# A change to a kernel

A Trainium2 kernel in Tile. Each change is traced through the code before it is run; then its result is given, and at the end why.

## The inputs

From the reference program:

~~~python
D_MODEL = 2048
BATCH = 1
SEQ = 256
DEPTH = 1
GRID_W = 64
CTX_LEN = 256
N_MIXERS = 2
S5_GROUP = 16
S5_GROUPS = D_MODEL // S5_GROUP
S5_STATE = 64
S5_DT_MIN = 0.001
S5_DT_MAX = 0.1
HG_HEADS = 16
HG_DK = D_MODEL // HG_HEADS
HG_DV = D_MODEL // HG_HEADS
HG_CHUNK = 32
MLP_HIDDEN = 4 * D_MODEL
NORM_EPS = 1e-6
DEPTH_2 = 2
CONV_DIM = D_MODEL // 2
CONV_GROUPS = 8
CONV_GROUP_DIM = CONV_DIM // CONV_GROUPS
CONV_WIDTH = 31
CONV_PAD = (CONV_WIDTH - 1) // 2
SGU_DIM = D_MODEL // 2
SGU_HEADS = 8
SGU_HEAD_DIM = SGU_DIM // SGU_HEADS
CHUNK = 128
IN_DIM = 2 * CONV_DIM + 2 * SGU_DIM
MIX_DIM = CONV_DIM + SGU_DIM
FNET_GROUPS = 8
FNET_GROUP_DIM = D_MODEL // FNET_GROUPS
D_FF = ((8 * D_MODEL + 3 * 256 - 1) // (3 * 256)) * 256
N_EVEN = (DEPTH_2 + 1) // 2
N_ODD = DEPTH_2 // 2
RMS_EPS = 1e-6
LN_EPS = 1e-5
_first_inputs = second_inputs
_narrow_inputs = second_inputs
_drawn_inputs = setup_inputs
def setup_inputs(seed=0):
    out = dict(first_inputs(seed))
    for name, value in second_inputs(seed + 1).items():
        if name != "x":
            out[name + "_2"] = value
    return out
def setup_inputs(seed=0):
    import zlib
    import numpy as np
    out = dict(_drawn_inputs(seed))
    spreads = {}
    factors = {}
    for name, (base, spread) in spreads.items():
        noise = np.random.default_rng([zlib.crc32(name.encode()), seed]).standard_normal(out[name].shape)
        drawn = base * np.exp(spread * noise) if base else spread * noise
        out[name] = __import__('jax').numpy.asarray(drawn.astype(out[name].dtype))
    for name, factor in factors.items():
        out[name] = (out[name] * factor).astype(out[name].dtype)
    return out
~~~

## The kernel

This version passes the check below. Parts that the changes do not touch are left out, as marked.

~~~python
import math
from contextlib import ExitStack
import numpy as np
import concourse.bacc as bacc
import concourse.bass as bass
import concourse.tile as tile
from concourse import mybir
from concourse.bass_utils import run_bass_kernel_spmd
F32 = mybir.dt.float32
F32R = mybir.dt.float32r
I32 = mybir.dt.int32
AF = mybir.ActivationFunctionType
ALU = mybir.AluOpType
PSUM = bass.MemoryType.PSUM
P = 128
D = 2048
KT = 16
T = 256
G = 128
NB = 4
GB = 32
L = 8
NC_ = 32
EPS = 1e-6
LN_EPS = 1e-5
MAGIC = 12582912.0
# ... lines 27 to 37 stand in the diff
PARTS = (2, 2, 1, 1)
DPOOL = "BCEG"
ORDER = "m0:1 e0:4 c0 m0 e0 m1:1 s0 e1:4 m1 e1 m2 e2+z0:4 s1 m3 e2+z0 e3+z1:4 s2 e3+z1 s3 z2 z3"
class K:
    def __init__(self, ctx, tc, aps):
        self.ctx, self.tc, self.nc, self.a = ctx, tc, tc.nc, aps
        nc = self.nc
        self.ctx_head = ctx
        self.cp = ctx.enter_context(tc.tile_pool(name="cp", bufs=1))
        self.psp = None
        self.ident = self.cp.tile([P, P], F32, name="ident")
        nc.sync.dma_start(self.ident, aps["ident"])
        self.ones = self.cp.tile([P, P], F32, name="ones")
        nc.gpsimd.memset(self.ones, 1.0)
        self.n = 0
    def ps(self, tag="ps"):
        self.n += 1
        return self.psp.tile([P, 512], F32, tag=tag, bufs=self.bufs[tag], name=f"{tag}{self.n}")
    def psum(self, ctx, name, bufs):
        self.psp = ctx.enter_context(self.tc.tile_pool(name=name, bufs=1, space=PSUM))
        self.bufs = bufs
    def transpose(self, out, in_):
        self.nc.tensor.transpose(out, in_, self.ident[: in_.shape[0], : in_.shape[0]])
# ... lines 61 to 67 left out
def accurate_exp(nc, tmp, out, z):
    n, r, zc, s = tmp(0), tmp(1), tmp(2), tmp(3).bitcast(I32)
# ... lines 70 to 78 left out
def accurate_sincos(nc, tmp, sn, cs, z):
    k, r, m, q = (tmp(i) for i in range(4))
# ... lines 81 to 99 left out
def rstd_of(nc, pool, out, ssq, n, eps, shape, nm):
    v = pool.tile(shape, F32, tag=f"rv{nm}", name=f"rv{nm}")
    t = pool.tile(shape, F32, tag=f"rt{nm}", name=f"rt{nm}")
# ... lines 103 to 108 left out
def cmul(eng, tmp, out, a, b):
    ar, ai = a
    eng.tensor_tensor(tmp[:, :, 0, :], ai, b[:, :, 1, :], op=ALU.mult)
    eng.tensor_tensor(tmp[:, :, 1, :], ai, b[:, :, 0, :], op=ALU.mult)
    eng.tensor_tensor(out[:, :, 0, :], ar, b[:, :, 0, :], op=ALU.mult)
    eng.tensor_tensor(out[:, :, 1, :], ar, b[:, :, 1, :], op=ALU.mult)
    eng.tensor_tensor(out[:, :, 0, :], out[:, :, 0, :], tmp[:, :, 0, :], op=ALU.subtract)
    eng.tensor_tensor(out[:, :, 1, :], out[:, :, 1, :], tmp[:, :, 1, :], op=ALU.add)
def head(k, raw, ctx):
    nc, tc, a = k.nc, k.tc, k.a
    V, Pl, S, TE = nc.vector, nc.gpsimd, nc.scalar, nc.tensor
    hq = k.ctx_head.enter_context(tc.tile_pool(name="hq", bufs=1))
    b3 = k.ctx_head.enter_context(tc.tile_pool(name="b3", bufs=3, reuse_waits="tile"))
# ... lines 122 to 128 stand in the diff
    st = hp.tile([P, KT, 32], F32, name="st")
    rs = hp.tile([P, 2, NC_], F32, name="rs")
    lam = hp.tile([P, 2, G], F32, name="lam")
    sh = [P, G]
    with ExitStack() as bx:
        b1, b2 = (bx.enter_context(tc.tile_pool(name=f"b{n}", bufs=n, reuse_waits="tile")) for n in (1, 2))
        pools = b1, b2, b3
        PW = b2.tile([P, 8, 2, G], F32, tag="EL", name="PW", bufs=3)
        lr, li = PW[:, 1, 0], PW[:, 1, 1]
        sp = b2.tile([P, 3, GB, 16], F32, tag="C", name="sp").rearrange("p a b c -> p (a b c)").rearrange("p (n g) -> p n g", g=G)
        ldt, zr, zi, er, sn, cs = (sp[:, i] for i in range(6))
        for d in range(2):
            v = a["s5_log_dt"][d]
            nc.sync.dma_start(ldt[64 * d : 64 * d + 64], bass.AP(v.tensor, v.offset, [[0, 64], [1, G]]))
        nc.scalar.dma_start(lam, a["s5_a"])
        cc = b1.tile([P, 2, KT], F32, name="cc")
        nc.scalar.dma_start(cc, a["cond"])
        dc = b1.tile([P, GB], F32, name="dc")
        V.memset(dc, 0.0)
        V.memset(st, 0.0)
        V.memset(PW[:, 0, 0, :], 1.0)
        V.memset(PW[:, 0, 1, :], 0.0)
        S.activation(st[:, :, 0:2].rearrange("p k r -> p r k"), cc, AF.Silu)
        tok = k.tok = k.cp.tile([P, 2 * P + 24], F32, name="tok")
        nc.scalar.dma_start(tok, a["tok"])
        ssq = [k.ps() for _ in range(2)]
        for b in range(NB):
            for i in range(2):
                u = uT[b][:, i]
                nc.sync.dma_start(u, a["xu"][:, b, i])
                sq = b3.tile([P, 2, 4, L * 16], F32, tag="X", name=f"xq{b}_{i}", bufs=XBUFS).rearrange("p a b c -> p (a b c)")
                S.activation(sq, u.rearrange("p g c -> p (g c)"), AF.Square)
                for h in range(2):
                    TE.matmul(ssq[i], lhsT=tok[:, 0:P], rhs=sq[:, 512 * h : 512 * h + 512],
                              start=(b + h == 0), stop=(b + h == NB))
        for q in range(4):
            nc.scalar.dma_start(dc[32 * q : 32 * q + 16, :], a["s5_d"][q])
        acc = {}
        first = mod_matmul(k, raw, 0, st, acc)
        for _ in range(8):
            next(first)
        def tmp(n):
            return sp[:, 6 + n]
        dt = ldt
        accurate_exp(nc, tmp, dt, ldt)
        are, aim = lam[:, 0], lam[:, 1]
        V.tensor_tensor(zr, are, dt, op=ALU.mult)
        V.tensor_tensor(zi, aim, dt, op=ALU.mult)
        accurate_exp(nc, tmp, er, zr)
        accurate_sincos(nc, tmp, sn, cs, zi)
        V.tensor_tensor(lr, er, cs, op=ALU.mult)
        V.tensor_tensor(li, er, sn, op=ALU.mult)
        rss = b1.tile([P, 2, NC_], F32, name="rss")
        for i in range(2):
            V.tensor_reduce(rss[:, i], ssq[i].rearrange("p (g c) -> p c g", c=NC_), op=ALU.add, axis=mybir.AxisListType.X)
        rstd_of(nc, b1, rs.rearrange("p s c -> p (s c)"), rss.rearrange("p s c -> p (s c)"), D, EPS, [P, 2 * NC_], "x")
        ptmp = b3.tile([P, 2, 4, G], F32, tag="Z", name="ptmp", bufs=ZBUFS).rearrange("p r a g -> p a r g")
        def times(out, n, a, b):
            cmul(V, ptmp[:, :n], out, tuple(t.unsqueeze(1).broadcast_to([P, n, G]) for t in a), b)
        for lo, n in ((1, 1), (2, 2), (4, 3)):
# ... lines 189 to 201 stand in the diff
            tmps = b3.tile([P, 2, 4, G], F32, tag="Z", name="tmps", bufs=ZBUFS)
            nr, den, rd, tt = (tmps[:, 0, i] for i in range(4))
            CF = tmps[:, 1, 0:2]
            V.tensor_scalar(nr, lr, -1.0, None, op0=ALU.add)
            V.tensor_tensor(den, are, are, op=ALU.mult)
            V.tensor_tensor(tt, aim, aim, op=ALU.mult)
            V.tensor_tensor(den, den, tt, op=ALU.add)
            V.reciprocal(rd, den)
            V.tensor_tensor(tt, rd, den, op=ALU.mult)
            V.tensor_scalar(tt, tt, -1.0, 2.0, op0=ALU.mult, op1=ALU.add)
            V.tensor_tensor(rd, rd, tt, op=ALU.mult)
# ... lines 213 to 215 left out
            V.tensor_tensor(CF[:, 0], den, rd, op=ALU.mult)
            V.tensor_tensor(den, li, are, op=ALU.mult)
            V.tensor_tensor(tt, nr, aim, op=ALU.mult)
            V.tensor_tensor(den, den, tt, op=ALU.subtract)
            V.tensor_tensor(CF[:, 1], den, rd, op=ALU.mult)
            for h in range(2):
                pc = b3.tile([P, 2, 4, G], F32, tag="Z", name=f"pc{h}", bufs=ZBUFS).rearrange("p r a g -> p a r g")
                times(pc, 4, (CF[:, 0], CF[:, 1]), PW[:, 4 * h : 4 * h + 4])
                for ri, sign in ((0, 1.0), (1, -1.0)):
                    S.mul(R[0:64, ri, 4 * h : 4 * h + 4], pc[0:64, :, ri], sign)
                    S.mul(R[64:128, ri, 4 - 4 * h : 8 - 4 * h], pc[64:128, ::-1, ri], sign)
            dl = b1.tile([P, 16], F32, name="dl")
# ... lines 228 to 230 left out
            shp = [P, GB, 16]
            V.tensor_tensor(dd, dl.unsqueeze(1).broadcast_to(shp), dc.unsqueeze(2).broadcast_to(shp), op=ALU.mult)
            for i in range(4):
                times(WP[:, i + 1 : i + 2, 0:2], 1, (WP[:, i, 0], WP[:, i, 1]), WP[:, i : i + 1, 0:2])
            S.copy(WP[:, :, 2, :], WP[:, :, 1, :])
            S.mul(WP[:, :, 1, :], WP[:, :, 1, :], -1.0)
            yield
        vecs = {}
        work = mod_vectors(k, raw, b3, st, vecs)
        ahead = (t for g in [first] + [mod_matmul(k, raw, b, st, acc) for b in range(1, NB)] for t in g)
        za = []
        bt = [s5_batch(k, pools, act, za, b, rs, uT[b], Q, R, WP, dd, bms, acc, ahead, work) for b in range(NB)]
        bt[0]["c"] = coefficients()
        for item in ORDER.split():
            names, n = (item.split(":") + ["99"])[:2]
            gens = [bt[int(t[1])][t[0]] for t in names.split("+")]
            for _ in range(int(n)):
                gens = [g for g in gens if not next(g, 1)]
        for _ in work:
            pass
    return za, vecs, act
def mod_vectors(k, raw, pool, st, vecs):
    nc = k.nc
    for v in (2, 4):
        ps = k.ps("ab")
        for kt in range(KT):
            for h in range(2):
                t = raw.tile([P, 1024], F32, tag="raw", name=f"wv{v}_{kt}_{h}")
                o = v // 2 * D + D + h * 1024
                nc.sync.dma_start(t, k.a["w_mod"][kt * P : (kt + 1) * P, o : o + 1024])
                for i in range(2):
                    s = 2 * h + i
                    nc.tensor.matmul(ps[32 * s : 32 * s + 32, :], lhsT=st[:, kt, :], rhs=t[:, i * 512 : (i + 1) * 512],
                                     start=(kt == 0), stop=(kt == KT - 1), tile_position=(0, 32 * s))
            if kt < KT - 1:
                yield
        vr = pool.tile([P, 4, P], F32, tag="W4", name=f"vv{v}").rearrange("p a b -> p (a b)")
        nc.scalar.copy(vr, ps)
        ps = k.ps("ab")
# ... lines 270 to 276 left out
        yield
class ModVectors:
# ... lines 279 to 284 left out
    def steps(self, raw, v):
        nc = self.k.nc
        for kt in range(KT):
            for h in range(2):
                t = raw.tile([P, 1024], F32, tag="raw", name=f"wv{v}_{kt}_{h}")
# ... lines 290 to 293 left out
                yield
# ... lines 295 to 298 left out
def mod_matmul(k, raw, b, st, acc):
    nc, a, TE = k.nc, k.a, k.nc.tensor
    parts = PARTS[b]
    n = 512 // parts
    for h in range(parts):
        ps = k.ps("ab")
        for kq in range(8):
            if parts == 1:
                ch = [raw.tile([P, 2, n], F32, tag="raw", name=f"wm{b}_{kq}_{v}") for v in range(2)]
            else:
                t = raw.tile([P, 2, 2, n], F32, tag="raw", name=f"wm{b}_{h}_{kq}")
# ... lines 310 to 313 left out
            for v in range(2):
                for par in range(2):
                    s = 2 * v + par
                    kt = kq * 2 + par
                    TE.matmul(ps[32 * s : 32 * s + 32, :n], lhsT=st[:, kt, :], rhs=ch[v][:, par, :],
                              start=(kt < 2), stop=(kt >= 14), tile_position=(0, 32 * s))
            if kq == 7:
                acc[b, h] = ps
            yield
def s5_batch(k, pools, act, za, b, rs, ub, Q, R, WP, dd, bms, acc, ahead, work):
    nc, a = k.nc, k.a
    b1, b2, b3 = pools
    V, Pl, S, TE = nc.vector, nc.gpsimd, nc.scalar, nc.tensor
# ... lines 327 to 361 stand in the diff
            vr = b3.tile([P, 4, P], F32, tag="W4", name=f"vr{b}_{h}").rearrange("p a b -> p (a b)")
            S.copy(vr[:, : nb * P], acc[b, h][:, : nb * P])
            ps = k.ps()
            for i in range(nb):
                k.transpose(ps[:, i * P : (i + 1) * P], vr[:, i * P : (i + 1) * P])
            vt = ps[:, : nb * P].rearrange("p (b s r) -> p b s r", b=nb, s=4)
            sm = b1.tile([P, 4, 2, 2], F32, tag="sm", name=f"sm{b}_{h}")[:, :nb]
            k0 = 4 * b + nb * h
            bm = k.bmod.rearrange("p (v k) -> p k v", v=6)[:, k0 : k0 + nb, 0:2]
            V.tensor_tensor(sm, vt[:, :, 0::2, 0:2], bm.unsqueeze(3).broadcast_to([P, nb, 2, 2]), op=ALU.add)
            V.tensor_tensor(sm, sm, vt[:, :, 1::2, 0:2], op=ALU.add)
            gn = k.g_mix_pre[:, k0 : k0 + nb].unsqueeze(2).broadcast_to([P, nb, 2])
            V.scalar_tensor_tensor(sm[:, :, 1, :], sm[:, :, 1, :], 1.0, gn, op0=ALU.add, op1=ALU.mult)
            smg = b1.tile([P, 8, 16], F32, tag="smg", name=f"smg{b}_{h}")[:, :, : 4 * nb]
            V.tensor_tensor(smg, sm.rearrange("p b v r -> p (b v r)").unsqueeze(1).broadcast_to([P, 8, 4 * nb]),
                            k.tok[:, P + 16 : P + 24].unsqueeze(2).broadcast_to([P, 8, 4 * nb]), op=ALU.mult)
            ps = k.ps()
            TE.matmul(ps[:, 0 : 32 * nb], lhsT=k.tok[:, P + 24 :], rhs=smg, start=True, stop=True)
            ab = b1.tile([P, 4, 4, 8], F32, tag="ab", name=f"ab{b}_{h}")[:, :, :nb]
            V.tensor_copy(ab.rearrange("p v b i -> p b i v"),
                          ps[:, 0 : 32 * nb].rearrange("p (i b v) -> p b i v", i=8, b=nb))
            for j in range(0, nb, 2):
                g0 = 8 * (nb * h + j)
                if b >= U_ACT:
                    for g in range(16):
                        for i, u in enumerate(us):
                            w, z = (ab[:, 2 * v + i, j + g // 8, g % 8].unsqueeze(1) for v in (1, 0))
                            S.activation(u[:, g0 + g], u[:, g0 + g], AF.Identity, scale=w, bias=z)
                    continue
                for i, u in enumerate(us):
                    uh = u[:, g0 : g0 + 16]
                    for v, op in ((1, ALU.mult), (0, ALU.add)):
                        V.tensor_tensor(uh, uh, ab[:, 2 * v + i, j : j + 2].rearrange("p b i -> p (b i)").unsqueeze(2)
                                        .broadcast_to([P, 16, NC_]), op=op)
            yield
    def inputs():
# ... lines 398 to 427 stand in the diff
    def scan():
        Ct = tl["C"] = b2.tile([P, 3, GB, 16], F32, tag="C", name=f"C{b}")
# ... lines 430 to 494 stand in the diff
                                  lhsT=bm[:, ri, 2 * q + d : 2 * q + d + 2, :].rearrange("p d h -> p (d h)"),
                                  rhs=Z[:, ri, q, c], start=(ri + d == 0), stop=False, tile_position=(0, 32 * q))
            for q in range(4):
                TE.matmul(pk[32 * q : 32 * q + 32, 112:128], lhsT=k.ident[:, 32 * q : 32 * q + 32], rhs=dd[:, gg // 4],
                          start=False, stop=True, tile_position=(0, 32 * q))
            Kp = b3.tile([P, 15, 16], F32, tag="Kp", name=f"Kp{b}_{s}", bufs=3)
            S.copy(Kp.rearrange("p s h -> p (s h)"), pk[:, 0:240])
            W4 = b3.tile([P, 4, P], F32, tag="W4", name=f"W4{b}_{s}")
            for q in range(4):
                v = Kp[32 * q : 32 * q + 16, 7:15, :]
                nc.scalar.dma_start(W4[:, q, :], bass.AP(v.tensor, v.offset, [v.ap[0], [-16, L], [1, P]]))
            SN = b3.tile([P, 2, 4, NC_], F32, tag="SN", name=f"SN{b}_{s}", bufs=3)
            gs = slice(gl, gl + 4)
            S.copy(SN[0:64].rearrange("p r g c -> p c r g"), EL[0:64, :, :, gs])
            S.copy(SN[64:128].rearrange("p r g c -> p c r g"), EL[64:128, ::-1, :, gs])
            wait.append((s, Z, W4, SN))
            if len(wait) > ZLAG:
                product(*wait.pop(0))
            for _ in range(int(WORK[b][s])):
                next(work, None)
            yield
        for w in wait:
            product(*w)
        pzs = [k.ps("py") for _ in range(2)]
        for jh, ps in enumerate(pzs):
            for j in range(4):
                k.transpose(ps[:, j * P : (j + 1) * P], zc[:, 4 * jh + j].rearrange("p i h -> p (i h)"))
        z = act.tile([P, 2, 4, T], F32R, tag=f"a{b}", name=f"z{b}")
        za.extend((z[:, 0, q], z[:, 1, q]) for q in range(4))
        for jh, ps in enumerate(pzs):
            pz = ps.rearrange("p (j q c) -> p j q c", j=4, q=4)
            zh, zl = (z[:, i].rearrange("p q (c j) -> p j q c", j=L)[:, 4 * jh : 4 * jh + 4] for i in range(2))
            S.copy(zh, pz)
            V.tensor_tensor(zl, pz, zh.bitcast(F32), op=ALU.subtract)
        yield
    return {"m": modulate(), "e": inputs(), "s": scan(), "z": outputs()}
class Dense:
# ... lines 532 to 534 left out
    def load(self, src, kc, wide):
# ... lines 536 to 539 left out
        t = self.raw.tile(sh, F32, tag="raw", name=f"wr{n}")
# ... lines 541 to 543 left out
        nc.scalar.copy(hi, t)
        self.low(n).tensor_tensor(lo, t, hi.bitcast(F32), op=ALU.subtract)
# ... lines 546 to 548 left out
    def chunks(self, src, nk, wide, pre):
        st = 1024 // wide
        for kc in range(0, nk, st):
# ... lines 552 to 556 left out
            for a in range(st):
                yield kc + a, hi[:, a], lo[:, a]
    def block(self, src, acts, pre=None, wide=512):
        k, nc = self.k, self.k.nc
        acc = [k.ps() for _ in range(wide // T)]
        nk = len(acts)
        for kt, hi, lo in self.chunks(src, nk, wide, pre):
            xh, xl = acts[kt]
            for nt in range(wide // P):
                o = acc[nt // 2][:, (nt % 2) * T : (nt % 2 + 1) * T]
                for i, (w, x) in enumerate(((hi, xh), (hi, xl), (lo, xh))):
# ... lines 568 to 571 left out
    def block_t(self, src, acts):
# ... lines 573 to 575 left out
        for kt, hi, lo in self.chunks(src, nk, 512, None):
            xh, xl = acts[kt]
            for tt in range(2):
                tk = slice(tt * P, (tt + 1) * P)
                for i, (w, x) in enumerate(((hi, xh), (lo, xh), (hi, xl))):
# ... lines 581 to 583 left out
def plain_src(nc, w, n0, k0=0):
    def f(kc, t):
        r = (k0 + kc) * P
        n = t.shape[1]
        nc.sync.dma_start(t, w[r : r + n * P, n0 : n0 + t.shape[2]].rearrange("(a p) n -> p a n", p=P))
    return f
def pieces(hl):
    h, l = hl
    return [(h[:, i, :], l[:, i, :]) for i in range(h.shape[1])]
class Norm:
# ... lines 594 to 597 left out
    def add(self, x, last=False):
        nc = self.k.nc
        n = x.shape[1]
        if self.n == 0:
            nc.scalar.activation(self.acc, x, AF.Square)
        else:
            sq = self.pool.tile([P, 4, T], F32, tag="ev2", name=f"nsq{self.name}_{self.n}")[:, :n]
            nc.scalar.activation(sq, x, AF.Square)
            if last:
                self.tail = sq
            else:
                dense_eng(nc, 'A').tensor_tensor(self.acc[:, :n], self.acc[:, :n], sq, op=ALU.add)
# ... lines 610 to 612 left out
    def tokens(self):
        k, nc = self.k, self.k.nc
        ps = k.ps()
        token_sums(nc, k, [[self.acc[:, 0]] + [self.tail[:, i] for i in range(self.tail.shape[1])]], [ps])
        out = self.pool.tile([P, 2], F32, tag="nrt", name=f"nrt{self.name}", bufs=2)
        rstd_of(nc, self.pool, out, ps[:, 0 : 2 * P : P], D, EPS, [P, 2], "n")
        return out
    def rows(self, rt):
        return spread(self.k, self.pool, rt, self.name)[:, 0:T]
def fold(nc, acc):
    e = dense_eng(nc, 'B')
    e.tensor_tensor(acc[:, 0:2], acc[:, 0:2], acc[:, 2:4], op=ALU.add)
    e.tensor_tensor(acc[:, 0], acc[:, 0], acc[:, 1], op=ALU.add)
def token_sums(nc, k, jobs, banks):
    nb = [2 * sum(len(j) for j in jobs[2 * b : 2 * b + 2]) for b in range(len(banks))]
    c = [0] * len(banks)
    for i in range(max(len(j) for j in jobs)):
        for j, tiles in enumerate(jobs):
# ... lines 631 to 636 left out
def spread(k, pool, r, nm):
    nc = k.nc
    n = r.shape[1]
    d = pool.tile([P, 4, P], F32, tag="sp", name=f"sp{nm}")
    nc.vector.tensor_tensor(d[:, :n], k.ident.unsqueeze(1).broadcast_to([P, n, P]),
                            r.unsqueeze(2).broadcast_to([P, n, P]), op=ALU.mult)
    ps = k.ps()
    nc.tensor.matmul(ps[:, : n * P], lhsT=k.ones, rhs=d[:, :n].rearrange("p a b -> p (a b)"), start=True, stop=True)
    return ps
def body(ctx, tc, aps):
    nc = tc.nc
    a = aps
    k = K(ctx, tc, aps)
    V, Pl, S, TE = nc.vector, nc.gpsimd, nc.scalar, nc.tensor
    hx = ExitStack()
    k.psum(hx, "psh", {"ps": 4, "py": 2, "ab": 2})
# ... lines 653 to 660 left out
    with hx:
        k.ctx_head = hx
        raw = hx.enter_context(tc.tile_pool(name="raw", bufs=4))
        with tc.block(schedule_with_timeline_sim=True):
            za, vecs, act = head(k, raw, ctx)
    k.psum(ctx, "psd", {"ps": 8})
    raw = ctx.enter_context(tc.tile_pool(name="raw2", bufs=6, reuse_waits="tile"))
    wp = ctx.enter_context(tc.tile_pool(name="wp", bufs=3, reuse_waits="tile"))
    mp = ctx.enter_context(tc.tile_pool(name="mp", bufs=1, reuse_waits="tile"))
    hid = ctx.enter_context(tc.tile_pool(name="hid", bufs=7, reuse_waits="tile"))
# ... lines 671 to 676 left out
    def scaled(hl, i, g):
        h, l = hl[i]
        S.activation(h, xT[:, i], AF.Copy, scale=g[:, i : i + 1])
        V.scalar_tensor_tensor(l, xT[:, i], g[:, i : i + 1], h.bitcast(F32), op0=ALU.mult, op1=ALU.subtract)
# ... lines 681 to 683 left out
    def halves(src, acts, first=0, cut=True):
        for j in range(first, 4):
            if j < 3 or not cut:
                for h, p in enumerate(dn.block(src(512 * j), acts)):
                    yield 4 * j + 2 * h, p
            else:
                for h in range(2):
                    yield 12 + 2 * h, dn.block(src(1536 + 256 * h), acts, wide=256)[0]
    gt1, sc2 = vecs[2], vecs[4]
    sh2, gt2 = (mp.tile([P, KT], F32, name=n) for n in ("sh2", "gt2"))
    V.tensor_tensor(gt1, gt1, g_mix_post, op=ALU.mult)
    V.scalar_tensor_tensor(sc2, sc2, 1.0, g_mlp_pre, op0=ALU.add, op1=ALU.mult)
    gs1 = mp.tile([P, KT], F32, name="gs1")
    V.tensor_tensor(gs1, gt1, sc2, op=ALU.mult)
    s_x = mp.tile([P, 4, T], F32, tag="ev2", name="s_x")
    x_ssq = mp.tile([P, 2], F32, name="x_ssq")
    def stream_sums():
        S.activation(s_x, xT[:, 0:4], AF.Square)
        for i in range(4, KT, 4):
            sq = mp.tile([P, 4, T], F32, tag="ev", name=f"xsq{i}", bufs=2)
            S.activation(sq, xT[:, i : i + 4], AF.Square)
            dense_eng(nc, 'C').tensor_tensor(s_x, s_x, sq, op=ALU.add)
        fold(nc, s_x)
        ps = k.ps()
# ... lines 708 to 726 left out
    def glu_out(i, n, pg, pa, k0):
        last = k0 + n == KT
        sg = mp.tile([P, 4, T], F32, tag="ev", name=f"sg{k0}", bufs=2)
# ... lines 730 to 732 left out
        for h, p in enumerate(pg):
            S.activation(sg[:, 2 * h : 2 * h + 2], bank(p), AF.Sigmoid)
        xg = [mp.tile([P, 2, T], F32, tag="sa", name=f"xg{k0}_{h}", bufs=2) for h in range(n // 2)]
# ... lines 736 to 739 left out
        for h, p in enumerate(pa()):
            hs = slice(2 * h, 2 * h + 2)
# ... lines 742 to 768 left out
    for _ in work:
# ... lines 770 to 774 left out
    ps = [k.ps(), k.ps()]
# ... lines 776 to 785 left out
    V.tensor_tensor(sx, sx, x_ssq, op=ALU.add)
# ... lines 787 to 791 left out
    def mlp_in(kc):
        for i in range(kc, kc + 2):
# ... lines 794 to 798 left out
            S.copy(h, xi)
            V.tensor_tensor(l, xi, h.bitcast(F32), op=ALU.subtract)
    def x_update(kc):
        y1, pw = upd
        V.tensor_tensor(y1[:, kc : kc + 2], y1[:, kc : kc + 2], pw.unsqueeze(1).broadcast_to([P, 2, T]), op=ALU.mult)
# ... lines 804 to 806 left out
    for c in range(4):
        hb = []
        for j in range(4):
            rl = mp.tile([P, 4, T], F32, tag="ev", name=f"rl{c}_{j}", bufs=2)
            hd = hid.tile([P, 2, 4, T], F32R, tag="hid", name=f"hd{c}_{j}")
            first = c + j == 0
            dn.low = (lambda n: dense_eng(nc, 'E')) if first else (lambda n: V)
# ... lines 814 to 817 left out
            for h, p in enumerate(dn.block(w_in[4 * c + j], ha, mlp_in if first else x_update if c == 0 and j == 1 else None)):
                S.activation(rl[:, 2 * h : 2 * h + 2], bank(p), AF.Relu)
            dense_eng(nc, 'F').tensor_tensor(rl, rl, rl, op=ALU.mult)
            S.copy(hd[:, 0], rl)
            dense_eng(nc, 'J').tensor_tensor(hd[:, 1], rl, hd[:, 0].bitcast(F32), op=ALU.subtract)
# ... lines 823 to 826 left out
        for kt, p in halves(lambda n: plain_src(nc, a["w_mlp_out"], n, c * 16), hb, cut=(c == 3)):
            yo = y[:, kt : kt + 2]
            if c == 0:
                S.copy(yo, bank(p))
# ... lines 831 to 838 left out
        if c == 2:
            dn.fill = None
            for _ in work:
# ... lines 842 to 845 left out
    def conv_src(i):
        def f(kc, t):
            for h, n0 in enumerate((1024 + 256 * i, 256 * i)):
# ... lines 849 to 852 left out
    dn.low = lambda n: dense_eng(nc, 'G')
    pr = n2.rows(n2.tokens()).unsqueeze(1)
    ca = act_pair("c")
    nx = Norm(k, mp, "y2x")
    def conv_in(kc):
        V.tensor_tensor(y[:, kc : kc + 2], y[:, kc : kc + 2], pr.broadcast_to([P, 2, T]), op=ALU.mult)
# ... lines 859 to 867 left out
    def copy_rows(pr, nm):
        r = mp.tile([P, T], F32, tag="nrstd", name=nm)
        S.copy(r, pr)
        return r.unsqueeze(1).broadcast_to([P, 2, T])
    pg, pa = dn.block(conv_src(0), ca, conv_in)
    rt = nx.tokens()
    rb = copy_rows(nx.rows(rt), "cr")
# ... lines 875 to 878 left out
    Pl.memset(cyv[:, :, 0:15], 0.0)
    Pl.memset(cyv[:, :, T + 15 :], 0.0)
# ... lines 881 to 888 left out
    def ln_a(q):
        pv = [k.ps(), k.ps()]
        for h in range(2):
            pc = pcs[q, h] = k.ps()
            sq = mp.tile([P, 2, T], F32, tag="sa", name=f"csq{q}_{h}", bufs=2)
            for j in range(2):
                TE.matmul(pc[:, j * T : (j + 1) * T], lhsT=cen, rhs=co[:, 4 * q + 2 * h + j], start=True, stop=True)
            S.activation(sq, bank(pc), AF.Square)
            for j in range(2):
                for tt in range(2):
                    c = 2 * j + tt
                    TE.matmul(pv[h][:, c * P : c * P + P], lhsT=sq[:, j, tt * P : (tt + 1) * P], rhs=k.ones,
                              start=True, stop=True)
        s8 = mp.tile([P, 8], F32, tag="s8", name=f"cs8{q}")
        for h in range(2):
            V.tensor_copy(s8[:, 4 * h : 4 * h + 4], pv[h][:, 0 : 512 : P])
        r8[q] = mp.tile([P, 8], F32, tag="r8", name=f"cr8{q}")
        rstd_of(nc, mp, r8[q], s8, P, LN_EPS, [P, 8], "c")
    def ln_b(q, h):
        k0 = 4 * q + 2 * h
        rs = mp.tile([P, 2, T], F32, tag="sa", name=f"crs{q}_{h}", bufs=2)
        S.copy(rs, bank(spread(k, mp, r8[q][:, 4 * h : 4 * h + 4], f"c{q}_{h}")))
        o = co[:, k0 : k0 + 2]
        V.tensor_tensor(o, bank(pcs[q, h]), rs, op=ALU.mult)
        for kt in range(k0, k0 + 2):
            S.activation(co[:, kt], co[:, kt], AF.Silu, scale=cv_g[:, kt : kt + 1], bias=cv_lb[:, kt : kt + 1])
        S.copy(ych[:, k0 : k0 + 2], o)
        V.tensor_tensor(ycl[:, k0 : k0 + 2], o, ych[:, k0 : k0 + 2].bitcast(F32), op=ALU.subtract)
    def conv_work():
        steps = [(LAG, lambda: ln_a(0)), (2 * LAG, lambda: ln_b(0, 0)), (2 * LAG, lambda: ln_b(0, 1))]
        n = 0
        for i in range(4):
            ps = bank(k.ps())
            for w in range(31):
                for j in range(2):
                    yield i + 1
# ... lines 925 to 932 left out
                    while steps and n >= 124 + steps[0][0]:
                        yield i + 1
                        steps.pop(0)[1]()
        for f in (lambda: ln_a(1), lambda: ln_b(1, 0), lambda: ln_b(1, 1)):
            for _ in range(LAG):
                yield 4
# ... lines 939 to 941 left out
    def fill():
        for _ in range(TAPS):
            if ready[1] is not None and ready[1] <= ready[0]:
                ready[1] = next(work, None)
    dn.fill = fill
    for i in range(4):
        if i:
            pg, pa = dn.block(conv_src(i), ca)
        sg = mp.tile([P, 2, T], F32, tag="ev", name=f"cs{i}", bufs=2)
        ct = mp.tile([P, 2, T], F32, tag="ev2", name=f"ct{i}")
        V.tensor_tensor(sg, bank(pg), rb, op=ALU.mult)
        S.activation(sg, sg, AF.Sigmoid)
        V.tensor_tensor(ct, bank(pa), rb, op=ALU.mult)
# ... lines 955 to 962 left out
        if i == 1:
            for h0 in range(0, 8, 4):
# ... lines 965 to 967 left out
                S.copy(wsT[:, h0 : h0 + 4], ps.rearrange("p (a b) -> p a b", a=4))
            for h0 in range(0, 8, 4):
                ps = k.ps()
                TE.matmul(ps, lhsT=k.ones, rhs=wsT[:, h0 : h0 + 4].rearrange("p a b -> p (a b)"), start=True, stop=True)
# ... lines 972 to 1047 left out
    def ffn(layer, nx, hs, tag, cut, done):
# ... lines 1049 to 1052 left out
        for nb in (4, 4, 3):
            hb = []
            for j in range(b0, b0 + nb):
                gs = mp.tile([P, 4, T], F32, tag="ev", name=f"{tag}g{j}", bufs=2)
# ... lines 1057 to 1093 left out
        ps = fps[g] = bank(k.ps())
# ... lines 1095 to 1108 left out
    for g in range(8):
        pq = mp.tile([P, 2, T], F32, tag="sa", name=f"pq{g}", bufs=2)
        V.tensor_tensor(pq, fps[g], rt.unsqueeze(2).broadcast_to([P, 2, T]), op=ALU.mult)
# ... lines 1112 to 1115 left out
        ps = k.ps()
# ... lines 1117 to 1124 left out
        up, dw = ps[:, 1:P], ps[:, P - 1 : 0 : -1]
# ... lines 1126 to 1132 left out
    ps = k.ps()
# ... lines 1134 to 1141 left out
    V.tensor_tensor(ol, o8, oh.bitcast(F32), op=ALU.subtract)
# ... lines 1143 to 1160 left out
    def tail(kt):
        if kt == 0:
            ot.extend(act.tile([P, 2, 512], F32, tag=f"a{q}", name=f"ot{q}") for q in range(4))
            gf.append(hid.tile([P, D], F32, tag="hid", name="gf"))
# ... lines 1165 to 1232 left out
~~~

## The check

Each version is built for the chip and then run in the instruction-level simulator with its race detector on. The run must end, and the outputs must be finite and agree with the reference within bounds. A version can fail by a data race, a semaphore race, a deadlock, NaN or inf, wrong values, a read of memory that it has not written, or a refusal by the build. The simulator fills memory that was never written with NaN and refuses most reads of bytes that still belong to an earlier tile. Tile gives a tile its slot at its first write; tiles of one tag take their slots in the order in which the code first writes them, while other ready work may be reordered; a deadlock over slots is found when the kernel is built. The race detector takes semaphore waits and drains, with what follows from them, as order. Queue order serves between TensorE's matmuls and transposes, except in the row-tile case below; on another engine it does not order a compute instruction's write after an earlier compute instruction's read, whatever the distance. It also counts as data races, when nothing orders them, two engines on one PSUM bank and 32-partition quadrant, reads included; two matmuls from different row tiles of one tiling mode into one bank and quadrant; and two Pool instructions in which different Q7 cores both read or both write the same 16 partitions, the cores being counted from each operand's start partition. A wait on an engine's compute instruction covers its earlier compute instructions. Most reads of SBUF or PSUM bytes last written under another tensor's name are refused, padding included.

## Change 1, to the kernel above

~~~diff
--- before.py
+++ after.py
@@ -27,11 +27,8 @@
 TAPS = 5
 LAG = 12
 AHEAD = 4
-X_ENG = ("vpvvpvvp", "ppvpvpvv", "vvvvvvvv", "vvpvvvvv")
-Z_ENG = ("pppppppp", "pppppppp", "pvpppppp", "ppppvppp")
 ZLAG = 2
 U_ACT = 4
-TREE = "vpvv"
 WORK = ("22222222", "22222222", "00000000", "00000000")
 MODS = ("22222222", "22222222", "22222222", "00000000")
 XBUFS, ZBUFS = 3, 4
@@ -122,7 +119,7 @@
     hp = k.ctx_head.enter_context(tc.tile_pool(name="hp", bufs=1))
     act = ctx.enter_context(tc.tile_pool(name="act", bufs=1, side="right", reuse_waits="tile"))
     uT = [act.tile([P, 2, GB, NC_], F32, tag=f"a{b}", name=f"u{b}") for b in range(NB)]
-    Q = hq.tile([P, 2, L, G], F32, name="Q")
+    Q = hq.tile([P, 2, G, L], F32, name="Q")
     R = hp.tile([P, 2, L, G], F32, name="R")
     WP = hp.tile([P, 5, 3, G], F32, name="WP")
     dd = hp.tile([P, GB, 16], F32, name="dd")
@@ -189,13 +186,14 @@
             times(PW[:, lo + 1 : lo + 1 + n], n, (PW[:, lo, 0], PW[:, lo, 1]), PW[:, 1 : 1 + n])
         times(WP[:, 0:1, 0:2], 1, (PW[:, 4, 0], PW[:, 4, 1]), PW[:, 4:5])
         for ri in range(2):
-            S.copy(Q[0:64, ri, 1:8], PW[0:64, 7:0:-1, ri])
-            S.copy(Q[0:64, ri, 0], WP[0:64, 0, ri])
-            S.copy(Q[64:128, ri, 0:7], PW[64:128, 1:8, ri])
-            S.copy(Q[64:128, ri, 7], WP[64:128, 0, ri])
+            qj = Q[:, ri].rearrange("p g j -> p j g")
+            S.copy(qj[0:64, 1:8], PW[0:64, 7:0:-1, ri])
+            S.copy(qj[0:64, 0], WP[0:64, 0, ri])
+            S.copy(qj[64:128, 0:7], PW[64:128, 1:8, ri])
+            S.copy(qj[64:128, 7], WP[64:128, 0, ri])
         bms = []
         for i in range(2):
-            bm = pools[0].tile([P, 2, 9, 16], F32, name=f"bm{i}")
+            bm = pools[0].tile([P, 3, 9, 16], F32, name=f"bm{i}")
             Pl.memset(bm, 0.0)
             bms.append(bm)
         def coefficients():
@@ -327,35 +325,31 @@
     gb = slice(b * GB, b * GB + GB)
     us = [ub[:, i] for i in range(2)]
     tl = {}
-    def outer(p, m, jh):
-        shp = [P, 4, L, 16] if jh else [P, 4, 16, L]
-        return (p.rearrange("p j g -> p g j").unsqueeze(3 if jh else 2).broadcast_to(shp),
-                m.unsqueeze(2 if jh else 3).broadcast_to(shp))
-    def build(tag, s, pw, pd, m, conj, jh):
-        c = (Z_ENG if conj else X_ENG)[b][s]
-        e = Pl if c == "p" else V
-        slot = "Z" if conj or c == "p" else "X"
-        out = b3.tile([P, 2, 4, L * 16], F32, tag=slot, name=f"{tag}{b}_{s}", bufs=ZBUFS if slot == "Z" else XBUFS)
-        tmp = b1.tile([P, 4, L * 16], F32, tag="tmp" + c, name=f"t{tag}{b}_{s}")
+    def build(tag, s, pw, pd, m, conj):
+        out = b3.tile([P, 3, 4, L * 16], F32, tag=tag, name=f"{tag}{b}_{s}", bufs=ZBUFS if conj else XBUFS)
+        gl = slice(4 * s, 4 * s + 4)
         gs = slice(b * GB + 4 * s, b * GB + 4 * s + 4)
-        gl = slice(4 * s, 4 * s + 4)
-        for o, p, i in ((tmp, pd[:, :, gl], 0), (out[:, 0], pw[:, 0, :, gs], 1), (out[:, 1], pw[:, 1, :, gs], 2)):
-            x, y = outer(p, m[i][:, gl], jh)
-            e.tensor_tensor(o.rearrange("p g (a c) -> p g a c", a=L if jh else 16), x, y, op=ALU.mult)
-        for i in range(2):
-            e.tensor_tensor(out[:, i], out[:, i], tmp, op=ALU.add)
+        shp = [P, 4, L, 16] if conj else [P, 4, 16, L]
+        for t, mt in enumerate(m):
+            if conj:
+                p = pd[:, :, gl] if t == 2 else pw[:, t, :, gs]
+                x, y = p.rearrange("p j g -> p g j").unsqueeze(3), mt[:, gl].unsqueeze(2)
+            else:
+                p = pd[:, gl] if t == 2 else pw[:, t, gs]
+                x, y = p.unsqueeze(2), mt[:, gl].unsqueeze(3)
+            V.tensor_tensor(out[:, t].rearrange("p g (a c) -> p g a c", a=shp[2]), x.broadcast_to(shp),
+                            y.broadcast_to(shp), op=ALU.mult)
         return out
     def modulate():
-        Bt = tl["B"] = b2.tile([P, 2, GB, 16], F32, tag="B", name=f"B{b}", bufs=3)
-        Bx = tl["Bx"] = b2.tile([P, 2, GB, 16], F32, tag="Bx", name=f"Bx{b}")
-        nc.scalar.dma_start(Bt, a["s5_b"][b])
-        qd = tl["qd"] = b2.tile([P, L, GB], F32, tag="qd", name=f"qd{b}")
-        (Pl if b else V).tensor_tensor(qd, Q[:, 0, :, gb], Q[:, 1, :, gb], op=ALU.subtract)
-        e = Pl if b else V
-        e.tensor_tensor(Bx[:, 0], Bt[:, 0], Bt[:, 1], op=ALU.subtract)
-        e.tensor_tensor(Bx[:, 1], Bt[:, 0], Bt[:, 1], op=ALU.add)
+        Bt = tl["B"] = b2.tile([P, 3, GB, 16], F32, tag="B", name=f"B{b}", bufs=3)
+        Bx = tl["Bx"] = b2.tile([P, GB, 16], F32, tag="Bx", name=f"Bx{b}")
+        nc.scalar.dma_start(Bt[:, 0:2], a["s5_b"][b])
+        qd = tl["qd"] = b2.tile([P, GB, L], F32, tag="qd", name=f"qd{b}")
+        V.tensor_tensor(qd, Q[:, 0, gb], Q[:, 1, gb], op=ALU.subtract)
+        V.tensor_tensor(Bx, Bt[:, 0], Bt[:, 1], op=ALU.subtract)
+        V.tensor_tensor(Bt[:, 2], Bt[:, 0], Bt[:, 1], op=ALU.add)
         for i, u in enumerate(us):
-            Pl.tensor_tensor(u, u, rs[:, i].unsqueeze(1).broadcast_to([P, GB, NC_]), op=ALU.mult)
+            V.tensor_tensor(u, u, rs[:, i].unsqueeze(1).broadcast_to([P, GB, NC_]), op=ALU.mult)
         parts = PARTS[b]
         nb = 4 // parts
         for h in range(parts):
@@ -398,30 +392,27 @@
         EC = tl["EC"] = b1.tile([P, NC_, 2, GB], F32, tag="EC", name=f"EC{b}")
         EL = tl["EL"] = b2.tile([P, NC_, 2, GB], F32, tag="EL", name=f"EL{b}", bufs=3)
         for s in range(GB // 4):
-            X = build("X", s, Q, tl["qd"], (tl["B"][:, 1], tl["Bx"][:, 0], tl["Bx"][:, 1]), False, False)
-            W1 = b3.tile([P, 4, 2, P], F32, tag="W1", name=f"W1{b}_{s}", bufs=2)
-            for hf in range(2):
+            X = build("X", s, Q, tl["qd"], (tl["Bx"], tl["B"][:, 2], tl["B"][:, 1]), False)
+            W1 = b3.tile([P, 3, 4, P], F32, tag="W1", name=f"W1{b}_{s}", bufs=2)
+            for t in range(3):
                 ps = k.ps()
-                for gi in range(2):
-                    for ri in range(2):
-                        k.transpose(ps[:, (gi * 2 + ri) * P : (gi * 2 + ri + 1) * P], X[:, ri, 2 * hf + gi])
-                S.copy(W1[:, 2 * hf : 2 * hf + 2].rearrange("p g r q -> p (g r q)"), ps)
+                for g in range(4):
+                    k.transpose(ps[:, g * P : (g + 1) * P], X[:, t, g])
+                S.copy(W1[:, t].rearrange("p g q -> p (g q)"), ps)
             pe = k.ps()
             pv = pe.rearrange("p (g r s c) -> p g r s c", g=4, r=2, s=2)
             for g in range(4):
-                for ri in range(2):
-                    for d in range(2):
-                        rows = slice(64 * d, 64 * d + 64)
-                        TE.matmul(pv[rows, g, ri], lhsT=W1[:, g, ri, rows], rhs=ub[:, :, 4 * s + g],
-                                  start=True, stop=True, tile_position=(0, 64 * d))
+                for d in range(2):
+                    rows = slice(64 * d, 64 * d + 64)
+                    u = ub[:, :, 4 * s + g, ::-1] if d else ub[:, :, 4 * s + g]
+                    TE.matmul(pv[rows, g], lhsT=W1[:, 2, g, rows], rhs=u.unsqueeze(1).broadcast_to([P, 2, 2, NC_]),
+                              start=True, stop=False, tile_position=(0, 64 * d))
+                    for ri in range(2):
+                        TE.matmul(pv[rows, g, ri], lhsT=W1[:, ri, g, rows], rhs=u, start=False, stop=(ri == 1),
+                                  tile_position=(0, 64 * d))
             gs = slice(4 * s, 4 * s + 4)
-            for d in range(2):
-                rows = slice(64 * d, 64 * d + 64)
-                ctx, lat = pv[rows, :, :, 0], pv[rows, :, :, 1]
-                if d:
-                    ctx, lat = ctx[:, :, :, ::-1], lat[:, :, :, ::-1]
-                S.copy(EC[rows, :, :, gs].rearrange("p c r g -> p g r c"), ctx)
-                S.copy(EL[rows, 1:, :, gs].rearrange("p c r g -> p g r c"), lat[:, :, :, 0 : NC_ - 1])
+            S.copy(EC[:, :, :, gs].rearrange("p c r g -> p g r c"), pv[:, :, :, 0])
+            S.copy(EL[:, 1:, :, gs].rearrange("p c r g -> p g r c"), pv[:, :, :, 1, 0 : NC_ - 1])
             for _ in range(int(MODS[b][s])):
                 next(ahead, None)
             yield
@@ -430,65 +421,63 @@
         nc.scalar.dma_start(Ct[:, 0:2], a["s5_c"][b])
         rd = tl["rd"] = b2.tile([P, L, GB], F32, tag="rd", name=f"rd{b}")
         V.scalar_tensor_tensor(rd, R[:, 0, :, gb], -1.0, R[:, 1, :, gb], op0=ALU.mult, op1=ALU.add)
-        Pl.tensor_tensor(Ct[:, 2], Ct[:, 1], Ct[:, 0], op=ALU.subtract)
-        Pl.tensor_tensor(Ct[:, 1], Ct[:, 1], Ct[:, 0], op=ALU.add)
+        V.tensor_tensor(Ct[:, 2], Ct[:, 1], Ct[:, 0], op=ALU.subtract)
+        V.tensor_tensor(Ct[:, 1], Ct[:, 1], Ct[:, 0], op=ALU.add)
         EC, EL = tl["EC"], tl["EL"]
         wr = WP[:, :, 0, gb]
         wx = WP[:, :, 1:3, gb]
         cnt = [0]
-        def mac(e, out, prev, lvl, n):
+        def mac(out, prev, lvl):
+            n = out.shape[1]
             shp = [P, n, 2, GB]
             cnt[0] += 1
-            if e is Pl:
-                t = b1.tile([P, 4, L * 16], F32, tag="tmpp", name=f"t_{b}_{cnt[0]}")
-                t1, t2 = (v.rearrange("p a (r g) -> p (a r) g", g=GB).rearrange("p (a r) g -> p a r g", r=2)[:, :n]
-                          for v in (t[:, 0:2], t[:, 2:4]))
-            else:
-                t1, t2 = (b1.tile([P, 4, 2, GB], F32, tag=f"t{i}", name=f"t{i}_{b}_{cnt[0]}")[:, :n] for i in (1, 2))
-            e.tensor_tensor(t1, prev, wr[:, lvl].unsqueeze(1).unsqueeze(1).broadcast_to(shp), op=ALU.mult)
-            e.tensor_tensor(t2, prev[:, :, ::-1, :], wx[:, lvl].unsqueeze(1).broadcast_to(shp), op=ALU.mult)
-            e.tensor_tensor(out, out, t1, op=ALU.add)
-            e.tensor_tensor(out, out, t2, op=ALU.add)
-        cur = EC
-        for lvl in range(5):
-            pr = cur.rearrange("p (n two) r g -> p n two r g", two=2)
-            n = 16 >> lvl
-            for i in range(0, n, 4):
-                m = min(n, 4)
-                mac(Pl if TREE[b] == "p" else V, pr[:, i : i + m, 1], pr[:, i : i + m, 0], lvl, m)
-            cur = pr[:, :, 1]
+            t1, t2 = (b1.tile([P, NC_ // 2, 2, GB], F32, tag=f"t{i}", name=f"t{i}_{b}_{cnt[0]}")[:, :n] for i in (1, 2))
+            V.tensor_tensor(t1, prev, wr[:, lvl].unsqueeze(1).unsqueeze(1).broadcast_to(shp), op=ALU.mult)
+            V.tensor_tensor(t2, prev[:, :, ::-1, :], wx[:, lvl].unsqueeze(1).broadcast_to(shp), op=ALU.mult)
+            V.tensor_tensor(out, out, t1, op=ALU.add)
+            V.tensor_tensor(out, out, t2, op=ALU.add)
+        def up(E):
+            cur = E
+            for lvl in range(5):
+                pr = cur.rearrange("p (n two) r g -> p n two r g", two=2)
+                mac(pr[:, :, 1], pr[:, :, 0], lvl)
+                cur = pr[:, :, 1]
+                yield
+        yield from up(EC)
         V.tensor_copy(EL[:, 0], EC[:, NC_ - 1])
-        yield
-        for c in range(1, NC_):
-            mac(V, EL[:, c : c + 1], EL[:, c - 1 : c], 0, 1)
-            if c % 4 == 3:
-                yield
+        yield from up(EL)
+        for lvl in range(3, -1, -1):
+            h = 1 << lvl
+            n = NC_ // (2 * h) - 1
+            v = EL[:, 2 * h - 1 : 2 * h - 1 + 2 * h * n].rearrange("p (n two h) r g -> p n two h r g", two=2, h=h)
+            mac(v[:, :, 1, 0], v[:, :, 0, 0], lvl)
+            yield
     def outputs():
         EL, Bt = tl["EL"], tl["B"]
         zc = us[0].rearrange("p g c -> p (g c)").rearrange("p (j s h) -> p j s h", j=L, s=8)
         wait = []
         def product(s, Z, W4, SN):
             py = k.ps("py")
-            for t in range(3):
+            for t in range(5):
                 for q in range(4):
-                    if t < 2:
-                        lt, rh = SN[:, t, q], Z[:, t, q]
+                    if t < 4:
+                        lt, rh = SN[:, t % 2, q], Z[:, min(t, 2), q]
                     else:
                         lt, rh = us[1][:, 4 * s + q, :], W4[:, q, :]
-                    TE.matmul(py[32 * q : 32 * q + 32, 0:P], lhsT=lt, rhs=rh, start=(t == 0), stop=(t == 2),
+                    TE.matmul(py[32 * q : 32 * q + 32, 0:P], lhsT=lt, rhs=rh, start=(t == 0), stop=(t == 4),
                               tile_position=(0, 32 * q))
             S.activation(zc[:, :, s, :], py[:, 0:P].rearrange("p (j h) -> p j h", j=L), AF.Gelu_apprx_tanh)
         for s in range(GB // 4):
             gl = 4 * s
             gg = b * GB + gl
-            Z = build("Z", s, R, tl["rd"], [tl["C"][:, i] for i in range(3)], True, True)
+            Z = build("Z", s, R, tl["rd"], [tl["C"][:, i] for i in (1, 2, 0)], True)
             bm = bms[s % 2]
             bv = bm[:, :, 0:8, :].rearrange("p r (g d) h -> p r g d h", d=2)
             for d in range(2):
                 rows = slice(64 * d, 64 * d + 64)
-                S.copy(bv[rows, :, :, d, :], Bt[rows, 0:2, gl : gl + 4, :])
+                S.copy(bv[rows, :, :, d, :], Bt[rows, :, gl : gl + 4, :])
             pk = k.ps("py")
-            for ri in range(2):
+            for ri in range(3):
                 for d, o, c in ((0, 112, slice(0, 128)), (1, 112, slice(112, 128)), (1, 0, slice(0, 112))):
                     for q in range(4):
                         TE.matmul(pk[32 * q : 32 * q + 32, o : o + c.stop - c.start],
~~~

### Trace

1. The diff, hunk by hunk.
 - Constants: `X_ENG`, `Z_ENG` and `TREE` go. `XBUFS, ZBUFS = 3, 4` stays.
 - `Q` becomes `[P, 2, G, L]`, in the same bytes.
 - The `Q` fill goes through the view `qj`, and `bm` grows to `[P, 3, 9, 16]`.
 - `build`: all on Vector, three planes per tile under tags X and Z; the `tmpv`/`tmpp` tiles and the adds go.
 - `modulate`: `Bt` has three planes, `Bx` one, `qd` is `[P, GB, L]`, and Pool work moves to Vector.
 - `inputs`: `W1` is `[P, 3, 4, P]`, with one PSUM bank per plane. A wide matmul starts each group, two more add to it, and direction 1 reads `u` reversed.
 - `scan`: `t1`/`t2` become `[P, 16, 2, GB]`, and a tree over `EL` replaces the serial chain.
 - `outputs`: five product terms, and three planes in the `pk` sums.

2. `Q` fill. `qj = Q[:, ri].rearrange("p g j -> p j g")` gives `[P, 8, 128]`. `qj[0:64, 1:8]` takes `PW[0:64, 7:0:-1, ri]`, 7 x 128 on both sides, and `qj[0:64, 0]` takes `WP[0:64, 0, ri]`. Rows 64 to 127 cover 0:7 and 7. All eight j are therefore written in each half before `qd` reads `Q`.

3. Does `build` keep the algebra? For X the planes are Q0(B0-B1), Q1(B0+B1) and (Q0-Q1)B1. Plane 0 plus plane 2 is Q0B0-Q1B1, and plane 1 plus plane 2 is Q1B0+Q0B1: the complex product. For Z, `(1, 2, 0)` gives R0·C1, R1·C2 and rd·C0, the three old terms in the same pairing. Shapes: `p.unsqueeze(2)` is [P,4,1,8] and `mt.unsqueeze(3)` is [P,4,16,1], both broadcast to [P,4,16,8]. The Z side gives [P,4,8,1] and [P,4,1,16]. The algebra holds.

4. The `pe` group. Does a `start` wipe a sum still in use? `pe` is one bank: 4·2·2·32 = 512 fp32. At g=0, d=0 the wide matmul writes columns 0 to 127 in quadrants 0 and 1 and sets their bits. ri=0 then adds on 0 to 63, ri=1 on 64 to 127. The d=1 trio uses quadrants 2 and 3. At g=1 the `start` clears the bits of the whole bank in those quadrants, but the Trainium skill's PSUM page states that only bits are cleared and data stay. Group g=0 has had its last matmul by then, so nothing is lost; g=3 ends at column 511.

5. Direction 1. The old copies reversed c when reading PSUM. Now `ub[:, :, 4 * s + g, ::-1]` reverses c inside each stream, so `pv[:, :, :, 0]` and `pv[:, :, :, 1, 0 : NC_ - 1]` already carry the order wanted. The operand is [P, 2 (step 0), 2, 32] against an output of [64, 2, 2, 32].

6. The `EL` tree. Slot 0 is `EC[:, 31]` and slots 1 to 31 are the local terms. Up-sweep level 0 adds slot 2n into 2n+1, and level 4 adds slot 15 into 31. Down-sweep lvl=3: h=8, n=1, v covers 15 to 30, and `v[:, :, 1, 0]` is slot 23 from slot 15. At lvl=0: h=1, n=15, v covers 1 to 30, and slots 2, 4, …, 30 take 1, 3, …, 29. This is an inclusive scan with the weights `WP[lvl]` by distance 1<<lvl.

7. `outputs`. t = 0..3 pairs SN0·Z0, SN1·Z1, SN0·Z2, SN1·Z2, then t=4 is `W4`. That equals SN0(Z0+Z2)+SN1(Z1+Z2). In `pk`, ri=0 and 1 use `bm` planes B0, B1, and ri=2 uses B0+B1 with Z2: the same identity. `start=(ri + d == 0)` still fires only at the first write of each quadrant.

8. Space. Many tiles grew; does the head still fit? Growth in bytes per partition:
 - X: 6144-4096 = 2048, times 3 = 6144.
 - Z: 2048 times 4 = 8192.
 - `W1`: 2048 times 2 = 4096.
 - `B`: 2048 times 3 = 6144.
 - `Bx`: -2048 times 2 = -4096.
 - `t1`, `t2`: 3072 each = 6144.
 - `bm`: 576 times 2 = 1152.
 - `tmpv`, `tmpp`: -4096.
 - Sum: +23680.

9. The total from printed tiles, after the change.
 - b3: X 18432, Z 24576, W1 12288, W4 6144, Kp 2880, SN 3072 = 67392.
 - b2: EL 24576, C 12288, B 18432, Bx 4096, qd 2048, rd 2048 = 63488.
 - b1: EC 8192, t1+t2 8192, bm 3456 = 19840, and about 2 KiB of small tiles (`smg`, `ab`, `rss`, `cc`, `dc`, `sm`, `dl`, `rvx`, `rtx`).
 - hp: R 8192, WP 7680, dd 2048, st 2048, rs 256, lam 1024 = 21248.
 - hq: Q 8192.
 - act: four tags of 8192 = 32768.
 - raw: 4 times 4096 = 16384.
 - cp: ident 512, ones 512, tok 1120 = 2144.
 - Sum without the small b1 tiles: 231456; with them about 233500.

10. Against the limit. The Trainium skill's SBUF page gives 224 KiB active per partition, about 208 KiB (212992) usable after the descriptor scratch. The printed tiles exceed that by roughly 20 KB, and exceed even 229376, the whole active partition. Are these pools open together? `hq`, `b3`, `hp` and `act` are entered before `bx`. `b1` and `b2` are entered inside `bx`, and every `s5_batch` runs inside it. `raw` is entered in `body` before `head`. Nothing printed closes one first. The same sum for the earlier version is about 209800, just under 212992, so the model agrees with a passing build. Omitted lines can only add tiles.

11. Could tags share space? Slots are `bufs` times the largest tile of a tag, and X, Z, W1, B, C and EL are distinct tags. `PW` already shares EL, `sp` shares C, and `xq` and `ptmp` share X and Z; all are counted once. The overflow stands.

12. Weighing. The algebra, the PSUM bits and the scan hold on the printed lines. The space overflow is certain on every schedule and is met at build, before any simulation. The forecast is that the build refuses the kernel for lack of SBUF in the head's pools.

Verdict before the run: the build refuses it (chance of passing: 4 in 100).

### Result

The version was refused by the build.

~~~text
ValueError: Not enough space for pool "b2" with 62 kb per partition, max_allocated=0 in MemoryType.SB. There was 39.25 kb per partition left
  Pool allocated at kernel.py:131
  line 1218, in kernel: with tile.TileContext(nc) as tc, ExitStack() as ctx:
~~~

## Trying a fix

Steps 8 to 10 found this. The message's 62 kb is step 9's b2 sum, 63488 bytes; 39.25 kb left is 40192, so 23296 bytes are missing. Step 8's growth of 23680 causes it. Fewer X, Z and W1 slots and four-wide `t1`/`t2` return 24576.

~~~diff
--- before.py
+++ after.py
@@ -32,5 +32,5 @@
 WORK = ("22222222", "22222222", "00000000", "00000000")
 MODS = ("22222222", "22222222", "22222222", "00000000")
-XBUFS, ZBUFS = 3, 4
+XBUFS, ZBUFS = 2, 3
 PARTS = (2, 2, 1, 1)
 DPOOL = "BCEG"
@@ -394,5 +394,5 @@
         for s in range(GB // 4):
             X = build("X", s, Q, tl["qd"], (tl["Bx"], tl["B"][:, 2], tl["B"][:, 1]), False)
-            W1 = b3.tile([P, 3, 4, P], F32, tag="W1", name=f"W1{b}_{s}", bufs=2)
+            W1 = b3.tile([P, 3, 4, P], F32, tag="W1", name=f"W1{b}_{s}", bufs=1)
             for t in range(3):
                 ps = k.ps()
@@ -428,13 +428,18 @@
         wx = WP[:, :, 1:3, gb]
         cnt = [0]
-        def mac(out, prev, lvl):
+        def part(out, prev, lvl):
             n = out.shape[1]
             shp = [P, n, 2, GB]
             cnt[0] += 1
-            t1, t2 = (b1.tile([P, NC_ // 2, 2, GB], F32, tag=f"t{i}", name=f"t{i}_{b}_{cnt[0]}")[:, :n] for i in (1, 2))
+            t1, t2 = (b1.tile([P, 4, 2, GB], F32, tag=f"t{i}", name=f"t{i}_{b}_{cnt[0]}")[:, :n] for i in (1, 2))
             V.tensor_tensor(t1, prev, wr[:, lvl].unsqueeze(1).unsqueeze(1).broadcast_to(shp), op=ALU.mult)
             V.tensor_tensor(t2, prev[:, :, ::-1, :], wx[:, lvl].unsqueeze(1).broadcast_to(shp), op=ALU.mult)
             V.tensor_tensor(out, out, t1, op=ALU.add)
             V.tensor_tensor(out, out, t2, op=ALU.add)
+        def mac(out, prev, lvl):
+            n = out.shape[1]
+            for i in range(0, n, 4):
+                e = min(n, i + 4)
+                part(out[:, i:e], prev[:, i:e], lvl)
         def up(E):
             cur = E
~~~

b3 gives back 18432 bytes and b1 6144, so 64768 remain for b2's 63488, a margin of 1280. Three Z slots hold `ptmp`, `tmps` and one `pc`, and the three tiles that `ZLAG` keeps alive; X and W1 are each consumed before reuse. Chunks within one tree level touch separate slots. The risk is a slot deadlock or a fault in the new matmuls that the build had hidden. Chance of passing: 77 in 100.

The patched version passed the check.

The pass confirms that b2 now fits, that the smaller slot counts cause no deadlock over slots, and that the change's algebra, scan and PSUM groups hold in the simulator; the patched version was not run on a chip. The patch cures the fault for the check. It leaves one `W1` slot, two X and three Z, and cuts the level operations into fours. No run tested a hunk alone.

## Why change 1 failed

The message bears out the deciding rule: a pool must fit in what is left when it is placed, and each tag costs its `bufs` times its largest tile, with every pool open at once counted. Before the change the kernel had only about 384 bytes spare. Its two-plane X and Z tiles and its four-row tree temporaries kept it inside.

On a chip. The build refuses this version, so no program exists and nothing reaches a chip.

The trace in hindsight. Steps 8 to 10 decided it. Step 8's growth and step 9's `b2` sum recount exactly. Step 10's "about 209800" for the earlier version rests on printed tiles alone; the message implies that left-out tiles likely fill most of the rest. The refusal settled only the space doubt. The patched version then ran the scan, `pe` and product algebra of steps 3 to 7 unchanged apart from the chunks in `mac`, and its pass supports them.

To carry over. When a change adds planes or widens temporaries in multi-buffered tiles, multiply each growth by its `bufs` and add up every pool open at once, since a kernel near the SBUF limit may have only a few hundred bytes spare.
